# A change to a kernel

A Trainium2 kernel in Tile for eight cores. Each change is traced through the code before it is run; then its result is given, and at the end why.

## The inputs

From the reference program:

~~~python
D_MODEL = 1024
BATCH = 1
SEQ = 1024
DEPTH = 1
CHUNK = 64
GDN_HEADS = 4
GDN_HEAD_DIM = 128
GDN_WIDTH = GDN_HEADS * GDN_HEAD_DIM
GDN_CONV = 4
SWA_HEADS = 8
SWA_KV_HEADS = 2
SWA_HEAD_DIM = 64
SWA_WIDTH = SWA_HEADS * SWA_HEAD_DIM
SWA_KV_WIDTH = SWA_KV_HEADS * SWA_HEAD_DIM
SWA_WINDOW = 128
SWA_WIN_CHUNKS = SWA_WINDOW // CHUNK
MIX_WIDTH = GDN_WIDTH + SWA_WIDTH
IN_SIZES = (3 * GDN_WIDTH, GDN_WIDTH, GDN_HEADS, GDN_HEADS, SWA_WIDTH, SWA_KV_WIDTH, SWA_KV_WIDTH)
IN_WIDTH = 4 * GDN_WIDTH + 2 * GDN_HEADS + SWA_WIDTH + 2 * SWA_KV_WIDTH
PEER_HEADS = 8
PEER_N_KEYS = 128
PEER_N_EXPERTS = PEER_N_KEYS * PEER_N_KEYS
PEER_QUERY_DIM = 256
PEER_HALF = PEER_QUERY_DIM // 2
PEER_TOPK = 16
PEER_TOKEN_BLOCK = 128
DEEPNORM_ALPHA = (2.0 * DEPTH) ** 0.25
DEEPNORM_BETA = (8.0 * DEPTH) ** -0.25
LN_EPS = 1e-5
RMS_EPS = 1e-6
L2_EPS = 1e-6
kernel_name = 'hybrid_gdn_swa_sink_peer_deepnorm'
_drawn_inputs = setup_float32
def setup_float32(seed: int = 0) -> dict:
    key = jax.random.key(0)
    ks = jax.random.split(key, 18)
    f32 = jnp.float32
    L = DEPTH
    nrm = lambda k, shape, s: jax.random.normal(k, shape, f32) * s
    x = jax.random.normal(ks[0], (BATCH, SEQ, D_MODEL), f32)
    w_in = nrm(ks[1], (L, D_MODEL, IN_WIDTH), D_MODEL ** -0.5)
    gdn_conv_w = nrm(ks[2], (L, GDN_CONV, 3 * GDN_WIDTH), GDN_CONV ** -0.5)
    gdn_a_log = jnp.log(jax.random.uniform(ks[3], (L, GDN_HEADS), f32, 1.0, 16.0))
    dt = jnp.exp(jax.random.uniform(ks[4], (L, GDN_HEADS), f32, math.log(1e-3), math.log(1e-1)))
    gdn_dt_bias = dt + jnp.log(-jnp.expm1(-dt))
    gdn_norm_w = 1.0 + nrm(ks[5], (L, GDN_HEAD_DIM), 0.02)
    swa_sinks = nrm(ks[6], (L, SWA_HEADS), 0.5)
    w_out = nrm(ks[7], (L, MIX_WIDTH, D_MODEL), DEEPNORM_BETA * MIX_WIDTH ** -0.5)
    ln1_g = 1.0 + nrm(ks[8], (L, D_MODEL), 0.02)
    ln1_b = nrm(ks[9], (L, D_MODEL), 0.02)
    peer_wq = nrm(ks[10], (L, D_MODEL, PEER_HEADS * PEER_QUERY_DIM), D_MODEL ** -0.5)
    peer_k1 = nrm(ks[11], (L, PEER_HEADS, PEER_N_KEYS, PEER_HALF), PEER_HALF ** -0.5)
    peer_k2 = nrm(ks[12], (L, PEER_HEADS, PEER_N_KEYS, PEER_HALF), PEER_HALF ** -0.5)
    peer_u = nrm(ks[13], (L, PEER_N_EXPERTS, D_MODEL), D_MODEL ** -0.5)
    peer_v = nrm(ks[14], (L, PEER_N_EXPERTS, D_MODEL), DEEPNORM_BETA)
    ln2_g = 1.0 + nrm(ks[15], (L, D_MODEL), 0.02)
    ln2_b = nrm(ks[16], (L, D_MODEL), 0.02)
    return {'x': x, 'w_in': w_in, 'gdn_conv_w': gdn_conv_w, 'gdn_a_log': gdn_a_log,
            'gdn_dt_bias': gdn_dt_bias, 'gdn_norm_w': gdn_norm_w, 'swa_sinks': swa_sinks,
            'w_out': w_out, 'ln1_g': ln1_g, 'ln1_b': ln1_b, 'peer_wq': peer_wq,
            'peer_k1': peer_k1, 'peer_k2': peer_k2, 'peer_u': peer_u, 'peer_v': peer_v,
            'ln2_g': ln2_g, 'ln2_b': ln2_b}
def setup_float32(seed=0):
    import zlib
    import numpy as np
    out = dict(_drawn_inputs(seed))
    spreads = {}
    factors = {'gdn_norm_w': 3.111, 'swa_sinks': 8.0, 'ln2_g': 2.864, 'ln2_b': 2.858}
    for name, (base, spread) in spreads.items():
        noise = np.random.default_rng([zlib.crc32(name.encode()), seed]).standard_normal(out[name].shape)
        drawn = base * np.exp(spread * noise) if base else spread * noise
        out[name] = __import__('jax').numpy.asarray(drawn.astype(out[name].dtype))
    for name, factor in factors.items():
        out[name] = (out[name] * factor).astype(out[name].dtype)
    return out
def setup_inputs():
    return {k: jnp.asarray(v).astype(jnp.bfloat16) for k, v in setup_float32(0).items()}
~~~

## The kernel

This version passes the check below. Parts that the changes do not touch are left out, as marked.

~~~python
import math
from concourse import mybir
import concourse.bass as bass
F32 = mybir.dt.float32
BF = mybir.dt.bfloat16
I32 = mybir.dt.int32
A = mybir.AluOpType
AF = mybir.ActivationFunctionType
X = mybir.AxisListType.X
RG = [list(range(8))]
ALPHA = 2.0 ** 0.25
NEG = -1e30
STAGE = 9
KB = 1024
def input_shard_spec():
    ax = ("core_a", "core_b", "hbm")
    return {"peer_u": (None, ax, None), "peer_v": (None, ax, None)}
def bc(ap, n):
    return ap.unsqueeze(len(ap.shape)).to_broadcast([*ap.shape, n])
def kernel(tc, ins, outs):
    nc = tc.nc
    out = outs[0]
    V, S, G, P, SP = nc.vector, nc.scalar, nc.gpsimd, nc.tensor, nc.sync
    pid = nc.partition_id()
    def act(o, i, f, bias=None, scale=None, accum=None):
        kw = {}
        if bias is not None:
            kw["bias"] = bias
        if scale is not None:
            kw["scale"] = scale
        if accum is not None:
            kw["accum_out"] = accum
        return S.activation(o, i, f, **kw)
    with tc.sbuf_pool(name="big", bufs=1) as big, \
         tc.sbuf_pool(name="per", bufs=1) as per, \
         tc.psum_pool(name="ps", bufs=1) as psp:
        def bank(dt=F32):
            n = 512 if dt in (F32, I32) else 1024
            return psp.tile([128, n], dt, name="bank", tag="bank", bufs=8)
        def rsq(o, i, eps):
            n = i.shape[0]
            V.tensor_scalar(o, i, eps, None, op0=A.add)
            G.tensor_tensor(o, o, cst[0:n, 6:7].to_broadcast(list(o.shape)), op=A.pow)
        uT = big.tile([128, 8, 2048], BF, name="uT", offset=0)
        wcol = {}
        for nm_, off, n_ in (("k", 32, 512), ("v", 40, 512), ("z", 48, 512), ("q", 56, 512), ("s", 64, 768)):
            wcol[nm_] = big.tile([128, 8, n_], BF, name="w_" + nm_, offset=off * KB)
        uraw = [big.tile([128, 4, 1024], BF, name="uraw%d" % i, offset=(80 + 8 * i) * KB) for i in range(2)]
        diag = big.tile([128, 48, 128], BF, name="diag", offset=128 * KB)
        ident = per.tile([128, 128], BF, name="ident")
        identf = per.tile([128, 128], F32, name="identf")
        cst = per.tile([128, 8], F32, name="cst")
        hT = per.tile([128, 8, 128], BF, name="hT")
        kT = per.tile([128, 16, 128], BF, name="kT")
        iot = per.tile([128, 128, 16], BF, name="iot")
        iov = per.tile([128, 128], I32, name="iov")
        i16 = per.tile([128, 16, 16], BF, name="i16")
        pos = per.tile([128, 8, 50], I32, name="pos")
        with tc.sbuf_pool(name="front", bufs=1) as fr:
# ... lines 60 to 72 left out
            kraw = big.tile([128, 16, 128], BF, name="kraw", offset=76 * KB)
# ... lines 74 to 86 left out
            SP.dma_start(out=uraw[1][:], in_=ud[:, 4:8, :])
            ii = ft([128, 128], I32, name="ii", tag="ij", bufs=3)
            jj = ft([128, 128], I32, name="jj", tag="ij", bufs=3)
            xr = ft([128, 128], I32, name="xr", tag="ij", bufs=3)
            G.memset(identf[:], 0.0)
            G.affine_select(out=identf[:], in_=identf[:], pattern=[[-1, 128]], compare_op=A.not_equal, fill=1.0, base=0, channel_multiplier=1)
# ... lines 93 to 101 left out
            V.tensor_copy(ident[:], identf[:])
            ident_ = ident[:]
            onesf = ft([128, 128], F32, name="onesf")
            V.memset(onesf[:], 1.0)
# ... lines 106 to 109 left out
            minc = big.tile([128, 4, 128], BF, name="minc", offset=121 * KB)
# ... lines 111 to 117 left out
            flag = ft([128, 1], F32, name="flag")
            V.tensor_copy(flag[:], fsel[:, bass.ds(pid, 1)])
            onesb = ft([128, 1], BF, name="onesb")
            V.memset(onesb[:], 1.0)
            selr = [identf[0:4, r:r + 1].to_broadcast([4, 128]) for r in range(4)]
            ident4 = big.tile([128, 4, 128], BF, name="ident4", offset=143 * KB)
            V.tensor_tensor(xr[:], ii[:], jj[:], op=A.bitwise_xor)
            lev = big.tile([128, 7, 128], BF, name="lev", offset=112 * KB)
            for l in range(7):
                t = fr.tile([128, 128], I32, name="levt", bufs=2)
                V.tensor_scalar(t[:], xr[:], l, None, op0=A.logical_shift_right)
                V.tensor_scalar(lev[:, l, :], t[:], 1.0, None, op0=A.is_equal)
            V.tensor_copy(ident4[:], ident[:].unsqueeze(1).to_broadcast([128, 4, 128]))
            wrm = psp.tile([128, 512], F32, name="wrm", tag="bank", bufs=8)
            for i in range(16):
                P.matmul(wrm[:, 0:128], ident_, ident_, start=True, stop=True)
            xT = ft([128, 8, 192], BF, name="xT")
            xp = bank(BF)
            for k in range(8):
                P.transpose(xp[:, k * 128:(k + 1) * 128], x_own[:, k * 128:(k + 1) * 128], ident[:])
            V.tensor_copy(xT[:, 0:4, 64:192], xp[:, 0:512].rearrange("p (k t) -> p k t", k=4))
            act(xT[:, 4:8, 64:192], xp[:, 512:1024].rearrange("p (k t) -> p k t", k=4), AF.Copy)
            xp2 = bank(BF)
            for k in range(8):
                P.transpose(xp2[:, k * 64:(k + 1) * 64], x_halo[:, k * 128:(k + 1) * 128], ident[0:64, 0:64])
            V.tensor_scalar(xT[:, :, 0:64], xp2[:, 0:512].rearrange("p (k t) -> p k t", k=8), flag[:], None, op0=A.mult)
            vps = bank(BF)
            P.transpose(vps[:, 0:48], vrow[:], ident[0:48, 0:48])
            vT = ft([128, 64], F32, name="vT")
            V.tensor_copy(vT[:, 0:48], vps[:, 0:48])
            ms = tc.manual_schedule()
            ms.__enter__()
            def ev(w, o, i):
                if w:
                    act(o, i, AF.Copy)
                else:
                    V.tensor_copy(o, i)
            def mkdiag(t0, n0, n1):
                for i in range(n0, n1):
                    t, j = t0 + i // 4, i % 4
                    V.tensor_scalar(diag[:, t * 4 + j, :], ident[:], vT[:, j * 12 + t:j * 12 + t + 1], None, op0=A.mult)
            def silu2(o, src, nm):
                th = ft([128, 4, 128], F32, name="th" + nm, tag="e2")
                act(th[:], src, AF.Tanh, scale=0.5)
                V.scalar_tensor_tensor(o, th[:], 1.0, src, op0=A.add, op1=A.mult)
            pre = ft([128, 12, 131], BF, name="pre")
            kqv = {}
            def proj(nm, t0):
                pc = [bank(), bank()]
                for i in range(4):
                    for k in range(8):
                        P.matmul(pc[i // 2][:, (i % 2) * 131:(i % 2) * 131 + 131], wcol[nm][:, k, i * 128:(i + 1) * 128], xT[:, k, 61:192], start=(k == 0), stop=(k == 7))
                return pc
            def prev(nm, t0, pc, es):
                for i in range(2):
                    ev(es[i], pre[:, t0 + 2 * i:t0 + 2 * i + 2, :], pc[i][:, 0:262].rearrange("p (a b) -> p a b", a=2))
            def conv(nm, t0):
                cv = bank()
                for i in range(4):
                    t = t0 + i
                    for j in range(4):
                        P.matmul(cv[:, i * 128:(i + 1) * 128], diag[:, t * 4 + j, :], pre[:, t, j:j + 128], start=(j == 0), stop=(j == 3))
                r = ft([128, 4, 128], BF, name="c" + nm)
                silu2(r[:], cv[:].rearrange("p (a b) -> p a b", a=4), nm)
                kqv[nm] = r
            def sumsq(nm):
                c = kqv[nm]
                sq = ft([128, 4, 128], BF, name="sq", tag="sq")
                V.tensor_tensor(sq[:], c[:], c[:], op=A.mult)
                ps = bank()
                for h in range(4):
                    P.matmul(ps[:, h:h + 1], sq[:, h, :], onesb[:], start=True, stop=True)
                return ps
            pba = bank()
            for k in range(8):
                P.matmul(pba[:, 0:8], xT[:, k, 64:192], w_ba[:, k, :], start=(k == 0), stop=(k == 7))
            for i in range(24):
                P.matmul(wrm[:, 0:128], ident_, ident_, start=True, stop=True)
            mkdiag(4, 0, 4)
            vTb = ft([128, 48], BF, name="vTb")
            V.tensor_copy(vTb[:], vT[:, 0:48])
            y = ft([128, 8], F32, name="y")
            V.tensor_scalar(y[:, 0:4], pba[:, 0:4], -1.0, None, op0=A.mult)
            V.tensor_tensor(y[:, 4:8], pba[:, 4:8], small[:, 4:8], op=A.add)
            ab = ft([128, 8], F32, name="ab")
            V.scalar_tensor_tensor(ab[:], y[:], -1.0, y[:], op0=A.mult, op1=A.max)
            act(ab[:], ab[:], AF.Exp, scale=-1.0)
            ea = ft([128, 4], F32, name="ea")
# ... lines 206 to 208 left out
            for t0 in (8, 0):
                G.tensor_tensor(diag[:, t0 * 4:t0 * 4 + 16, :].rearrange("p (t j) c -> p t j c", t=4), ident[:].unsqueeze(1).unsqueeze(1).to_broadcast([128, 4, 4, 128]),
                                vTb[:].rearrange("p (j t) -> p t j", j=4)[:, t0:t0 + 4, :].unsqueeze(3).to_broadcast([128, 4, 4, 128]), op=A.mult)
            mkdiag(4, 4, 14)
            pck = proj("k", 4)
            sp = ft([128, 8], F32, name="sp")
            V.scalar_tensor_tensor(sp[:], y[:], 0.0, ab[:], op0=A.max, op1=A.add)
            g = ft([128, 4], F32, name="g")
            V.scalar_tensor_tensor(g[:], sp[:, 4:8], -1.0, ea[:], op0=A.mult, op1=A.mult)
            mkdiag(4, 14, 16)
            prev("k", 4, pck, (0, 1))
            pg = bank()
            P.matmul(pg[:, 0:4], triU[:], g[:], start=True, stop=True)
            P.matmul(pg[:, 4:8], onesf[:], g[:], start=True, stop=True)
            cat = ft([128, 5, 4], F32, name="cat")
            V.memset(cat[:, 2, :], 0.0)
# ... lines 225 to 239 left out
            pQ4 = pQ[:].rearrange("p (h i) -> p h i", h=4)
            P.matmul(pQ[:], ident_, minc[:].rearrange("p h i -> p (h i)"), start=True, stop=False)
            for h in range(4):
                P.matmul(pQ4[:, h, :], selr[h], rows[:], start=False, stop=(h == 3))
# ... lines 244 to 247 left out
            for h in range(4):
                P.matmul(pkk[:, h * 128:(h + 1) * 128], ck[:, h, :], ck[:, h, :], start=True, stop=True)
            pss = sumsq("k")
            ks = ft([128, 7, 4], F32, name="ks")
            V.tensor_scalar(ks[:, 0, :], pss[:, 0:4], 4e-6, None, op0=A.add)
            V.reciprocal(ks[:, 1, :], ks[:, 0, :])
            V.scalar_tensor_tensor(ks[:, 2, :], ks[:, 1, :], -1.0, ex[:, 1, :], op0=A.mult, op1=A.mult)
            ATn = ft([128, 4, 128], BF, name="ATn")
            for h in range(4):
                V.scalar_tensor_tensor(ATn[:, h, :], pkk[:, h * 128:(h + 1) * 128], ks[:, 2, h:h + 1], eQ[:, h, :], op0=A.mult, op1=A.mult)
            mlev = big.tile([128, 7, 4, 128], BF, name="mlev", offset=96 * KB)
            def mkl(l):
                V.tensor_tensor(mlev[:, l, :, :], ATn[:], lev[:, l, :].unsqueeze(1).to_broadcast([128, 4, 128]), op=A.mult)
            mkl(0)
            mkl(1)
            G.tensor_tensor(ks[:, 3, :], ks[:, 0, :], cst[:, 6:7].to_broadcast([128, 4]), op=A.pow)
            for l in range(2, 7):
                G.tensor_tensor(mlev[:, l, :, :], ATn[:], lev[:, l, :].unsqueeze(1).to_broadcast([128, 4, 128]), op=A.mult)
            pcv = proj("v", 8)
            prev("v", 8, pcv, (1, 1))
            for i in (2, 3):
                uraw.append(big.tile([128, 4, 1024], BF, name="uraw%d" % i, offset=(32 + 8 * (i % 2)) * KB))
# ... lines 270 to 279 left out
            fm1 = ft([128, 1], F32, name="fm1")
            G.tensor_scalar(fm1[:], flag[:], -1.0, None, op0=A.add)
            G.tensor_scalar(krow[:], krow[:], fm1[:], None, op0=A.mult)
            dg = big.tile([128, 4, 128], BF, name="dg", offset=140 * KB)
            def f_ks():
                V.tensor_scalar(ks[:, 5, :], ks[:, 2, :], -1.0, None, op0=A.mult)
                V.tensor_tensor(ks[:, 6, :], ex[:, 3, :], ks[:, 2, :], op=A.mult)
                V.scalar_tensor_tensor(ks[:, 4, :], ks[:, 0, :], 0.5, ks[:, 3, :], op0=A.mult, op1=A.mult)
                G.tensor_tensor(dg[:], ident4[:], bc(ex[:, 4, :], 128), op=A.mult)
            eq4 = ft([128, 4], F32, name="eq4")
            cq = ft([128, 4, 128], BF, name="cq")
# ... lines 291 to 294 left out
            def f_sq():
                psq = bank()
                for i in range(4):
                    for k in range(8):
                        P.matmul(psq[:, i * 128:(i + 1) * 128], wcol["s"][:, k, i * 128:(i + 1) * 128], xT[:, k, 64:192], start=(k == 0), stop=(k == 7))
                    if i == 3:
                        act(sqT[:], psq[:, 0:512].rearrange("p (a b) -> p a b", a=4), AF.Copy)
                    yield
# ... lines 303 to 320 left out
            qdT = big.tile([128, 4, 128], F32, name="qdT", offset=109 * KB)
            rhs = big.tile([128, 4, 2, 128], BF, name="rhs", offset=103 * KB)
            kd = big.tile([128, 4, 128], BF, name="kd", offset=111 * KB)
            def f_rhs():
# ... lines 325 to 328 left out
                for h in range(4):
                    P.transpose(ptk[:, h * 128:(h + 1) * 128], ck[:, h, :], ident_)
                tk = ptk[:, 0:512].rearrange("p (h d) -> p h d", h=4)
                yield
                V.tensor_tensor(rhs[:, :, 1, :], tk, bc(ex[:, 0, :], 128), op=A.mult)
                ptv = bank(BF)
                for h in range(4):
                    P.transpose(ptv[:, h * 128:(h + 1) * 128], kqv["v"][:, h, :], ident_)
                yield
                V.tensor_tensor(kd[:], tk, bc(ks[:, 6, :], 128), op=A.mult)
                for h in range(4):
                    act(rhs[:, h, 0, :], ptv[:, h * 128:(h + 1) * 128], AF.Copy, scale=ks[:, 4, h:h + 1])
                yield
                pR = bank()
                for h in range(4):
                    P.matmul(pR[:, h * 128:(h + 1) * 128], selr[h], rows[:], start=True, stop=True)
                act(eR[:], pR[:].rearrange("p (h i) -> p h i", h=4), AF.Exp)
                yield
            def utr(a, e):
                pu = bank(BF)
                for k in range(8):
                    P.transpose(pu[:, k * 128:(k + 1) * 128], uraw[a // 4][:, a % 4, k * 128:(k + 1) * 128], ident_)
                ev(e, uT[:, :, a * 128:(a + 1) * 128], pu[:].rearrange("p (k e) -> p k e", k=8))
            def f_kt():
                for a in range(2):
                    pu = bank(BF)
                    for k in range(8):
                        P.transpose(pu[:, k * 128:(k + 1) * 128], kraw[:, a * 8 + k, :], ident_)
                    ev(a, kT[:, a * 8:(a + 1) * 8, :], pu[:].rearrange("p (k e) -> p k e", k=8))
            import itertools
            fill = itertools.chain(f_rhs(), f_skv(), f_sq())
            XT, Xc = [None, None], [None, None]
            id2 = ident4[:, 0:2, :].rearrange("p h i -> p (h i)")
            G.iota(iot[:], pattern=[[1, 128], [0, 16]], base=0, channel_multiplier=0, allow_small_or_imprecise_dtypes=True)
            G.iota(iov[:], pattern=[[-1, 128]], base=127, channel_multiplier=0)
            G.iota(i16[:], pattern=[[0, 16], [1, 16]], base=0, channel_multiplier=0, allow_small_or_imprecise_dtypes=True)
            rowsij = [(0, 1, 16), (1, 1, 8), (2, 1, 5), (3, 1, 4), (4, 1, 3), (5, 3, 2), (8, 8, 1)]
            o = 0
            offs = []
            for i0, ni, nj in rowsij:
                offs.append(o)
                G.iota(pos[:, :, o:o + ni * nj].rearrange("p h (i j) -> p h i j", i=ni), pattern=[[0, 8], [16, ni], [1, nj]], base=16 * i0, channel_multiplier=0)
                o += ni * nj
            for hh in range(2):
                XT[hh] = fr.tile([128, 2, 128], BF, name="XT%d" % hh, bufs=2)
# ... lines 374 to 378 left out
                Xc[hh] = fr.tile([128, 2, 128], BF, name="X%d" % hh, bufs=2)
                act(Xc[hh][:], px[:, 0:256].rearrange("p (h i) -> p h i", h=2), AF.Copy)
            for l in range(1, 7):
                R = [None, None]
                for hh in range(2):
# ... lines 384 to 387 left out
                    R[hh] = fr.tile([128, 2, 128], BF, name="R%d" % hh, bufs=2)
                    ev(hh, R[hh][:], pr[:, 0:256].rearrange("p (h i) -> p h i", h=2))
                next(fill, None)
                for hh in range(2):
# ... lines 392 to 397 left out
                    if l < 6:
                        Xn = fr.tile([128, 2, 128], BF, name="X%d" % hh, bufs=2)
                        ev(hh, Xn[:], pn[:, 256:512].rearrange("p (h i) -> p h i", h=2))
                        Xc[hh] = Xn
                    XTn = fr.tile([128, 2, 128], BF, name="XT%d" % hh, bufs=2)
# ... lines 403 to 405 left out
            uw = big.tile([128, 4, 2, 128], BF, name="uw", offset=105 * KB)
            mb = big.tile([128, 4, 2, 128], BF, name="mb", offset=107 * KB)
# ... lines 408 to 422 left out
            mball = big.tile([128, 8, 1024], BF, name="mball", offset=112 * KB)
# ... lines 424 to 440 left out
            def scores(par):
                pS[par] = bank()
                o = pS[par][:]
                p0 = par * 64
                msk = (qrow[p0:p0 + 64, :], krow[p0:p0 + 64, :, :].rearrange("p a b -> p (a b)"))
                P.matmul(o, msk[0], msk[1], start=True, stop=False, skip_group_check=True)
                for m in range(4):
                    for c in range(2):
                        P.matmul(o[c * 64:c * 64 + 64, m * 128:(m + 1) * 128], sqT[p0:p0 + 64, m, c * 64:c * 64 + 64], skd[p0:p0 + 64, m // 2, c * 64:c * 64 + 128], start=False, stop=False, skip_group_check=True)
                P.matmul(o, msk[0], msk[1], start=False, stop=True, skip_group_check=True)
            def smax(par):
                V.tensor_reduce(mx[par][:], pS[par][:].rearrange("p (a b) -> p a b", a=4), axis=X, op=A.max)
                V.scalar_tensor_tensor(m2[par][:], mx[par][:], 0.125, snk[:, par, :], op0=A.mult, op1=A.max)
                V.tensor_scalar(nm[par][:], m2[par][:], -1.0, None, op0=A.mult)
                V.tensor_tensor(es[par][:], snk[:, par, :], m2[par][:], op=A.subtract)
            def sexp(par):
                for m in range(4):
                    act(pr_[par][:, m, :], pS[par][:, m * 128:(m + 1) * 128], AF.Exp, bias=nm[par][:, m:m + 1], scale=0.125, accum=ls[par][:, m:m + 1])
                act(es[par][:], es[par][:], AF.Exp)
            def snorm(par):
                V.tensor_tensor(ls[par][:], ls[par][:], es[par][:], op=A.add)
                V.reciprocal(ls[par][:], ls[par][:])
                G.tensor_tensor(pr_[par][:], pr_[par][:], bc(ls[par][:], 128), op=A.mult)
            pcq = proj("q", 0)
            prev("q", 0, pcq, (1, 0))
# ... lines 466 to 481 left out
            w_out = big.tile([128, 8, 1024], BF, name="w_out", offset=128 * KB)
            SP.dma_start(out=w_out[:], in_=ins["w_out"][0].rearrange("(k p) n -> p k n", p=128))
            wq = [None] * 4
            def ldwq(i, off):
                wq[i] = big.tile([128, 8, 512], BF, name="wq%d" % i, offset=off * KB)
                SP.dma_start(out=wq[i][:], in_=wqd[:, :, i * 512:(i + 1) * 512])
# ... lines 488 to 490 left out
            for h in range(4):
                P.matmul(pqk[:, h * 128:(h + 1) * 128], ck[:, h, :], cq[:, h, :], start=True, stop=True)
            G.tensor_tensor(qdT[:], eR[:], cq[:], op=A.mult)
            for h in range(4):
# ... lines 495 to 497 left out
            def g_rest():
                pss = sumsq("q")
                act(thz[:], pz[:].rearrange("p (h d) -> p h d", h=4), AF.Tanh, scale=0.5)
                V.tensor_scalar(eq4[:], pss[:, 0:4], 128e-6, 4 * 128e-12, op0=A.mult, op1=A.add)
                yield
                pqw = bank()
                for h in range(4):
                    P.matmul(pqw[:, h * 128:(h + 1) * 128], uw[:, h, 1, :], qkT[:, h, :], start=True, stop=True)
                V.tensor_tensor(qpT[:], qdT[:], pqw[:].rearrange("p (h i) -> p h i", h=4), op=A.subtract)
                yield
                for h in range(4):
                    if h % 2 == 0:
                        P.matmul(po[h // 2][:, 0:256], ident_, zb[:, 0:2, :].rearrange("p h t -> p (h t)"), start=True, stop=False)
                    P.matmul(po[h // 2][:, (h % 2) * 128:(h % 2) * 128 + 128], qkT[:, h, :], uw[:, h, 0, :], start=False, stop=False)
                ldwq(3, 104)
                yield
                ppt = [bank(BF), bank(BF)]
                for par in range(2):
                    for m in range(4):
                        P.transpose(ppt[par][:, m * 128:(m + 1) * 128], pr_[par][:, m, :], ident_)
                    ev(par, pT[par][:], ppt[par][:, 0:512].rearrange("p (a b) -> p a b", a=4))
                    yield
                V.scalar_tensor_tensor(zw[:], thz[:], 1.0, pz[:].rearrange("p (h d) -> p h d", h=4), op0=A.add, op1=A.mult)
                G.tensor_scalar(normb[:], normb[:], 0.5, None, op0=A.mult)
                G.tensor_tensor(zw[:], zw[:], normb[:].unsqueeze(1).to_broadcast([128, 4, 128]), op=A.mult)
                pO = [bank(), bank()]
                for par in range(2):
                    p0 = par * 64
                    for kv in range(2):
                        for c in range(2):
                            P.matmul(pO[par][p0:p0 + 64, :].rearrange("p (a b) -> p a b", a=4)[:, 2 * kv:2 * kv + 2, c * 64:c * 64 + 64], sv[:, c, kv * 64:kv * 64 + 64], pT[par][:, 2 * kv:2 * kv + 2, c * 64:c * 64 + 64], start=True, stop=True)
                    act(mixS[p0:p0 + 64, :, :], pO[par][p0:p0 + 64, :].rearrange("p (a b) -> p a b", a=4), AF.Copy)
                    yield
            thz = ft([128, 4, 128], F32, name="thz", tag="e2")
            rest = g_rest()
            Sall = big.tile([128, 8, 512], BF, name="Sall", offset=96 * KB)
# ... lines 534 to 536 left out
            for c in range(1, 7):
                for hh in range(2):
                    pc = bank()
                    P.matmul(pc[:, 0:256].rearrange("p (h d) -> p h d", h=2), ident_, mbv[:, c, 2 * hh:2 * hh + 2, 1, :], start=True, stop=False)
                    for i in range(2):
                        h = 2 * hh + i
# ... lines 543 to 551 left out
            def pmx(n):
                pm[n] = bank()
                for k in range(4):
                    P.matmul(pm[n][:], mixS[:, k, :], w_out[:, 4 + k, n * 512:(n + 1) * 512], start=(k == 0), stop=False)
                for k in range(4 * n, 4 * n + 4):
                    for w in range(2):
                        P.matmul(pm[n][:, (k % 4) * 128:(k % 4 + 1) * 128], xT[:, k, 64:192], idal[:, w, :], start=False, stop=False)
# ... lines 559 to 564 left out
            oss = ft([128, 4], F32, name="oss")
            osq = ft([128, 128], F32, name="osq", tag="osq", bufs=2)
            ozw = ft([128, 4, 128], F32, name="ozw", tag="e2")
            for hh in range(2):
                for i in range(2):
                    act(osq[:], po[hh][:, i * 128:(i + 1) * 128], AF.Square, scale=128.0 ** -0.5, accum=oss[:, 2 * hh + i:2 * hh + i + 1])
            for hh in (1, 0):
                V.tensor_tensor(ozw[:, 2 * hh:2 * hh + 2, :], po[hh][:, 0:256].rearrange("p (h d) -> p h d", h=2), zw[:, 2 * hh:2 * hh + 2, :], op=A.mult)
            V.tensor_tensor(oss[:], oss[:], eq4[:], op=A.add)
            G.tensor_tensor(oss[:], oss[:], cst[:, 6:7].to_broadcast([128, 4]), op=A.pow)
            utr(0, 1)
            utr(1, 0)
            ofin = ft([128, 4, 128], BF, name="ofin")
            pot = [bank(BF), bank(BF)]
            for h in (0, 2, 1, 3):
                if h < 2:
                    V.tensor_scalar(ofin[:, h, :], ozw[:, h, :], oss[:, h:h + 1], None, op0=A.mult)
                else:
                    act(ofin[:, h, :], ozw[:, h, :], AF.Copy, scale=oss[:, h:h + 1])
            for h in (0, 2, 1, 3):
                P.transpose(pot[h // 2][:, (h % 2) * 128:(h % 2) * 128 + 128], ofin[:, h, :], ident_)
            for hh in range(2):
                ev(hh, mixG[:, 2 * hh:2 * hh + 2, :], pot[hh][:, 0:256].rearrange("p (a b) -> p a b", a=2))
            utr(2, 1)
            utr(3, 0)
            z1 = big.tile([128, 1024], F32, name="z1", offset=136 * KB)
# ... lines 591 to 603 left out
            for k2 in range(2):
# ... lines 605 to 607 left out
                for i in range(4):
                    k = 4 * k2 + i
                    if k2:
                        act(hT[:, k, :], pht[:, i * 128:(i + 1) * 128], AF.Identity, bias=vT[:, 56 + k:57 + k], scale=vT[:, 48 + k:49 + k])
                    else:
                        V.tensor_scalar(hT[:, k, :], pht[:, i * 128:(i + 1) * 128], vT[:, 48 + k:49 + k], vT[:, 56 + k:57 + k], op0=A.mult, op1=A.add)
            zh = z1
            hTa = big.tile([128, 8, 8, 128], BF, name="hTa", offset=64 * KB)
# ... lines 616 to 622 left out
            if STAGE == 1:
# ... lines 624 to 627 left out
                return
        late_cm = tc.sbuf_pool(name="late", bufs=1)
        with late_cm as lt:
            lt_ = lt.tile
            ident_ = ident[:]
            ln2g = lt_([128, 1024], BF, name="ln2g")
            ln2b = lt_([128, 1024], BF, name="ln2b")
            ln1gb = big.tile([128, 2, 1024], BF, name="ln1gb", offset=56 * KB)
            SP.dma_start(out=ln1gb[:, 0, :], in_=ins["ln1_g"][0].partition_broadcast(128))
            SP.dma_start(out=ln1gb[:, 1, :], in_=ins["ln1_b"][0].partition_broadcast(128))
            SP.dma_start(out=ln2g[:], in_=ins["ln2_g"][0].partition_broadcast(128))
            SP.dma_start(out=ln2b[:], in_=ins["ln2_b"][0].partition_broadcast(128))
            hal = lt_([128, 1024], F32, name="hal")
            G.tensor_tensor(hal[:], zh[:], ln1gb[:, 0, :], op=A.mult)
            G.tensor_tensor(hal[:], hal[:], ln1gb[:, 1, :], op=A.add)
            G.tensor_scalar(hal[:], hal[:], ALPHA, None, op0=A.mult)
            qT = big.tile([128, 16, 128], BF, name="qT", offset=128 * KB)
            qL = big.tile([128, 16, 128], BF, name="qL", offset=132 * KB)
            s1p = big.tile([128, 16, 128], F32, name="s1p", offset=120 * KB)
            for b in range(4):
                pq = bank()
                for i in range(4):
                    m = 4 * b + i
                    for k in range(8):
                        P.matmul(pq[:, i * 128:(i + 1) * 128], wq[m // 4][:, k, (m % 4) * 128:(m % 4 + 1) * 128], hT[:, k, :], start=(k == 0), stop=(k == 7))
                src = pq[:].rearrange("p (a t) -> p a t", a=4)
                act(qT[:, 4 * b:4 * b + 4, :], src, AF.Copy)
                V.tensor_tensor(qL[:, 4 * b:4 * b + 4, :], src, qT[:, 4 * b:4 * b + 4, :], op=A.subtract)
            def utr2(a):
                pu = bank(BF)
                for k in range(8):
                    P.transpose(pu[:, k * 128:(k + 1) * 128], uraw[a // 4][:, a % 4, k * 128:(k + 1) * 128], ident_)
                act(uT[:, :, a * 128:(a + 1) * 128], pu[:].rearrange("p (k e) -> p k e", k=8), AF.Copy)
            gl = [None, None]
            def hblk(hf, a):
                if hf == 0 and a % 8 == 0:
                    gl[a // 8] = big.tile([128, 8, 8, 8, 16], BF, name="gl%d" % (a // 8), offset=(96 - 2 * a) * KB)
                ph = bank()
                for k in range(8):
                    P.matmul(ph[:], uT[:, k, a * 128:(a + 1) * 128], hTa[:, :, k, hf * 64:hf * 64 + 64].rearrange("p s (j t) -> p j s t", j=4), start=(k == 0), stop=(k == 7))
                act(gl[a // 8][:, a % 8, hf * 4:hf * 4 + 4, :, :].rearrange("p j s t -> p (j s t)"), ph[:], AF.Gelu)
            for a in range(8, 12):
                utr2(a)
            mr = big.tile([128, 4, 128], F32, name="mr", offset=48 * KB)
            t16 = big.tile([128, 16, 16], F32, name="t16", offset=50 * KB)
            for b in range(4):
                pq = bank()
                for i in range(4):
                    m = 4 * b + i
                    P.matmul(pq[:, i * 128:(i + 1) * 128], qT[:, m, :], kT[:, (m % 2) * 8 + m // 2, :], start=True, stop=False)
                    P.matmul(pq[:, i * 128:(i + 1) * 128], qL[:, m, :], kT[:, (m % 2) * 8 + m // 2, :], start=False, stop=True)
                V.tensor_copy(s1p[:, 4 * b:4 * b + 4, :], pq[:].rearrange("p (a t) -> p a t", a=4))
                si = s1p[:, 4 * b:4 * b + 4, :].bitcast(I32)
                V.tensor_scalar(si, si, -128, None, op0=A.bitwise_and)
                V.tensor_tensor(si, si, iov[:].unsqueeze(1).to_broadcast([128, 4, 128]), op=A.bitwise_or)
                for i in range(4):
                    m = 4 * b + i
                    V.max(t16[:, m, 0:8], s1p[:, m, :])
                    V.match_replace(mr[:, i, :], t16[:, m, 0:8], s1p[:, m, :], -3e38)
                    V.max(t16[:, m, 8:16], mr[:, i, :])
            ixi = big.tile([128, 16, 16], I32, name="ixi", offset=51 * KB)
            V.tensor_scalar(ixi[:], t16[:].bitcast(I32), 127, None, op0=A.bitwise_and)
            ixf = lt_([128, 16, 16], BF, name="ixf")
            V.tensor_scalar(ixf[:], ixi[:], -1.0, 127.0, op0=A.mult, op1=A.add)
            vt = big.tile([128, 16, 1024], BF, name="vt", offset=112 * KB)
            SP.dma_start(out=vt[:], in_=ins["peer_v"][0].rearrange("(a p) d -> p a d", p=128))
            cand = big.tile([128, 8, 50], F32, name="cand", offset=52 * KB)
            tv = t16[:].rearrange("p (h two) r -> p h two r", two=2)
            for (i0, ni, nj), o in zip(rowsij, offs):
                V.tensor_tensor(cand[:, :, o:o + ni * nj].rearrange("p h (i j) -> p h i j", i=ni),
                                tv[:, :, 0, i0:i0 + ni].unsqueeze(3).to_broadcast([128, 8, ni, nj]),
                                tv[:, :, 1, 0:nj].unsqueeze(2).to_broadcast([128, 8, ni, nj]), op=A.add)
            ci = cand[:].bitcast(I32)
            V.tensor_scalar(ci, ci, -256, None, op0=A.bitwise_and)
            V.tensor_tensor(ci, ci, pos[:], op=A.bitwise_or)
            c16 = lt_([128, 8, 16], F32, name="c16")
            mr2 = lt_([128, 2, 50], F32, name="mr2")
            for h in range(8):
                V.max(c16[:, h, 0:8], cand[:, h, :])
                V.match_replace(mr2[:, h % 2, :], c16[:, h, 0:8], cand[:, h, :], -3e38)
                V.max(c16[:, h, 8:16], mr2[:, h % 2, :])
            ii_ = lt_([128, 2, 128], I32, name="ii_")
            cc_i = c16[:].rearrange("p h r -> p (h r)").bitcast(I32)
            V.tensor_scalar(ii_[:, 0, :], cc_i, 4, 15, op0=A.logical_shift_right, op1=A.bitwise_and)
            V.tensor_scalar(ii_[:, 1, :], cc_i, 15, None, op0=A.bitwise_and)
            ijf = lt_([128, 2, 8, 16], BF, name="ijf")
            V.tensor_copy(ijf[:].rearrange("p a h r -> p a (h r)"), ii_[:])
            V.tensor_scalar(cc_i, cc_i, -256, None, op0=A.bitwise_and)
            ge = lt_([128, 8, 16], F32, name="ge")
            V.tensor_tensor(ge[:], c16[:], c16[:, :, 0:1].to_broadcast([128, 8, 16]), op=A.subtract)
            for a in range(10):
                if a < 4:
                    utr2(12 + a)
                hblk(0, a)
            act(ge[:], ge[:], AF.Exp)
            gs = lt_([128, 8], F32, name="gs")
            V.tensor_reduce(gs[:], ge[:], axis=X, op=A.add)
            V.reciprocal(gs[:], gs[:])
            kin = lt_([128, 3, 128], BF, name="kin")
            V.tensor_tensor(kin[:, 2, :].rearrange("p (h r) -> p h r", h=8), ge[:], bc(gs[:], 16), op=A.mult)
            eq = big.tile([128, 8, 16, 16], BF, name="eq", offset=56 * KB)
            pr2 = big.tile([128, 8, 16, 16], BF, name="pr2", offset=60 * KB)
            ixv = ixf[:].rearrange("p (h two) r -> p h two r", two=2)
            for w in range(2):
                for h in range(8):
                    V.tensor_tensor(eq[:, h, :, :], bc(ijf[:, w, h, :], 16), i16[:], op=A.is_equal)
                    V.tensor_tensor(pr2[:, h, :, :], eq[:, h, :, :], ixv[:, h, w, :].unsqueeze(1).to_broadcast([128, 16, 16]), op=A.mult)
                nif = lt.tile([128, 128], F32, name="nif", bufs=2)
                V.tensor_reduce(nif[:], pr2[:].rearrange("p h r i -> p (h r) i"), axis=X, op=A.add)
                V.tensor_copy(kin[:, w, :], nif[:])
            for a in range(10, 16):
                hblk(0, a)
            pk = bank(BF)
            for w in range(3):
                P.transpose(pk[:, w * 128:(w + 1) * 128], kin[:, w, :], ident_)
            kix = lt_([128, 3, 128], BF, name="kix")
            V.tensor_copy(kix[:], pk[:, 0:384].rearrange("p (w t) -> p w t", w=3))
            Gr = big.tile([128, 4, 8, 512], BF, name="Gr", offset=32 * KB)
            for q in range(4):
                Gs = lt.tile([128, 128, 32], BF, name="Gs", bufs=2)
                for b2 in range(2):
                    t0 = q * 32 + b2 * 16
                    oh1 = lt.tile([128, 128, 16], BF, name="oh1", bufs=2)
                    oh2 = lt.tile([128, 128, 16], BF, name="oh2", bufs=2)
                    kb = lambda w: kix[:, w, t0:t0 + 16].unsqueeze(1).to_broadcast([128, 128, 16])
                    V.tensor_tensor(oh1[:], iot[:], kb(0), op=A.is_equal)
                    V.tensor_tensor(oh2[:], iot[:], kb(1), op=A.is_equal)
                    V.tensor_tensor(oh2[:], oh2[:], kb(2), op=A.mult)
                    hblk(1, 4 * q + 2 * b2)
                    hblk(1, 4 * q + 2 * b2 + 1)
                    for t4 in range(4):
                        pg = bank()
                        for t in range(4):
                            P.matmul(pg[:, t * 128:(t + 1) * 128], oh2[:, :, t4 * 4 + t], oh1[:, :, t4 * 4 + t], start=True, stop=True)
                        c0 = b2 * 16 + t4 * 4
                        act(Gs[:, :, c0:c0 + 4].rearrange("p n t -> p t n"), pg[:].rearrange("p (t n) -> p t n", t=4), AF.Copy)
                with tc.collective(replica_groups=RG, shared_outs=[Gr[:, q, :, :]], sems=1, stream="g") as cc:
                    inc = cc.remote_dma_broadcast_einops(Gr[:, q, :, :], Gs[:].rearrange("p (s a) t -> p s (a t)", s=8), remote_sem=cc.sems[0], rearrange="R P S F -> S P R F")
                    cc.wait_inc(cc.sems[0], inc, acquire=[Gr[:, q, :, :]])
            def gate(q):
                for a in range(16):
                    d = gl[a // 8][:, a % 8, 2 * q:2 * q + 2, :, :]
                    V.tensor_tensor(d, d, Gr[:, q, :, a * 32:a * 32 + 32].rearrange("p s (j t) -> p j s t", j=2), op=A.mult)
            fin = big.tile([128, 8, 1024], BF, name="fin", offset=0)
            yr = big.tile([128, 1024], BF, name="yr", offset=16 * KB)
            fo = big.tile([128, 1024], BF, name="fo", offset=18 * KB)
            z2 = big.tile([128, 1024], F32, name="z2", offset=20 * KB)
            ybs = [big.tile([128, 1024], BF, name="yb%d" % i, offset=(24 + 2 * i) * KB) for i in range(4)]
            st2 = lt_([128, 2, 6], F32, name="st2")
            mv2 = lt_([128, 2], F32, name="mv2")
            rs2 = lt_([128, 2], F32, name="rs2")
            ov = out[0].rearrange("(r p) f -> p r f", p=128)
            yv = lambda a, j: gl[a // 8][:, a % 8, j, :, :].rearrange("p s t -> p (s t)")
            def norm2(g):
                gsl = slice(32 * g, 32 * g + 32)
                for n in range(2):
                    c = slice(n * 512, (n + 1) * 512)
                    V.tensor_tensor(z2[gsl, c], hal[gsl, c], yr[gsl, c], op=A.add)
                    V.bn_stats(st2[gsl, n, :], z2[gsl, c])
                V.bn_aggr(mv2[gsl, :], st2[gsl, :, :].rearrange("p a b -> p (a b)"))
                act(rs2[gsl, 0:1], mv2[gsl, 1:2], AF.Sqrt, bias=cst[gsl, 1:2])
                V.reciprocal(rs2[gsl, 0:1], rs2[gsl, 0:1])
                V.scalar_tensor_tensor(rs2[gsl, 1:2], mv2[gsl, 0:1], -1.0, rs2[gsl, 0:1], op0=A.mult, op1=A.mult)
                act(z2[gsl, 512:1024], z2[gsl, 512:1024], AF.Identity, bias=rs2[gsl, 1:2], scale=rs2[gsl, 0:1])
                V.scalar_tensor_tensor(z2[gsl, 0:512], z2[gsl, 0:512], mv2[gsl, 0:1], ln2g[gsl, 0:512], op0=A.subtract, op1=A.mult)
                V.scalar_tensor_tensor(fo[gsl, 0:512], z2[gsl, 0:512], rs2[gsl, 0:1], ln2b[gsl, 0:512], op0=A.mult, op1=A.add)
                V.tensor_tensor(z2[gsl, 512:1024], z2[gsl, 512:1024], ln2g[gsl, 512:1024], op=A.mult)
                V.tensor_tensor(fo[gsl, 512:1024], z2[gsl, 512:1024], ln2b[gsl, 512:1024], op=A.add)
                with tc.collective(replica_groups=RG, shared_outs=[fin[gsl, :, :]], sems=1, stream="f") as cc:
                    inc = cc.remote_dma_broadcast_einops(fin[gsl, :, :], fo[gsl, :], remote_sem=cc.sems[0], repeat="R p f -> S p R f")
# ... lines 798 to 800 left out
            gate(1)
            if True:
                for j in range(8):
                    py = [bank(), bank()]
# ... lines 805 to 810 left out
                    with tc.collective(replica_groups=RG, shared_outs=[yr[rows, :]], shared_ins=[yb[:]], sems=1, stream="y") as cc:
                        inc = cc.remote_dma_broadcast_einops(yr[rows, :], yb[:], remote_sem=cc.sems[0], reduce="R (S p) n -> S p n", op=A.add)
                        cc.wait_inc(cc.sems[0], inc, acquire=[yr[rows, :]], acquire_for_writing=[yb[:]])
                    if j < 2:
# ... lines 815 to 820 left out
~~~

## The check

Each version is built for the chip and then run in the instruction-level simulator with its race detector on. The run must end, and the outputs must be finite and agree with the reference within bounds. A version can fail by a data race, a semaphore race, a deadlock, NaN or inf, wrong values, a read of memory that it has not written, or a refusal by the build. The simulator fills memory that was never written with NaN and refuses most reads of bytes that still belong to an earlier tile. Tile gives a tile its slot at its first write; tiles of one tag take their slots in the order in which the code first writes them, while other ready work may be reordered; a deadlock over slots is found when the kernel is built. The race detector takes semaphore waits and drains, with what follows from them, as order. Queue order serves between TensorE's matmuls and transposes, except in the row-tile case below; on another engine it does not order a compute instruction's write after an earlier compute instruction's read, whatever the distance. It also counts as data races, when nothing orders them, two engines on one PSUM bank and 32-partition quadrant, reads included; two matmuls from different row tiles of one tiling mode into one bank and quadrant; and two Pool instructions in which different Q7 cores both read or both write the same 16 partitions, the cores being counted from each operand's start partition. A wait on an engine's compute instruction covers its earlier compute instructions. Most reads of SBUF or PSUM bytes last written under another tensor's name are refused, padding included.

## Change 1, to the kernel above

~~~diff
--- before.py
+++ after.py
@@ -145,6 +145,8 @@
             P.transpose(vps[:, 0:48], vrow[:], ident[0:48, 0:48])
             vT = ft([128, 64], F32, name="vT")
             V.tensor_copy(vT[:, 0:48], vps[:, 0:48])
+            for i in range(10):
+                P.matmul(wrm[:, 0:128], ident_, ident_, start=True, stop=True)
             ms = tc.manual_schedule()
             ms.__enter__()
             def ev(w, o, i):
@@ -676,15 +678,13 @@
                     m = 4 * b + i
                     P.matmul(pq[:, i * 128:(i + 1) * 128], qT[:, m, :], kT[:, (m % 2) * 8 + m // 2, :], start=True, stop=False)
                     P.matmul(pq[:, i * 128:(i + 1) * 128], qL[:, m, :], kT[:, (m % 2) * 8 + m // 2, :], start=False, stop=True)
-                V.tensor_copy(s1p[:, 4 * b:4 * b + 4, :], pq[:].rearrange("p (a t) -> p a t", a=4))
-                si = s1p[:, 4 * b:4 * b + 4, :].bitcast(I32)
-                V.tensor_scalar(si, si, -128, None, op0=A.bitwise_and)
-                V.tensor_tensor(si, si, iov[:].unsqueeze(1).to_broadcast([128, 4, 128]), op=A.bitwise_or)
+                V.scalar_tensor_tensor(s1p[:, 4 * b:4 * b + 4, :].bitcast(I32), pq[:].bitcast(I32).rearrange("p (a t) -> p a t", a=4), -128, iov[:].unsqueeze(1).to_broadcast([128, 4, 128]), op0=A.bitwise_and, op1=A.bitwise_or)
+                for m in range(4 * b, 4 * b + 4):
+                    V.max(t16[:, m, 0:8], s1p[:, m, :])
                 for i in range(4):
-                    m = 4 * b + i
-                    V.max(t16[:, m, 0:8], s1p[:, m, :])
-                    V.match_replace(mr[:, i, :], t16[:, m, 0:8], s1p[:, m, :], -3e38)
-                    V.max(t16[:, m, 8:16], mr[:, i, :])
+                    V.match_replace(mr[:, i, :], t16[:, 4 * b + i, 0:8], s1p[:, 4 * b + i, :], -3e38)
+                for i in range(4):
+                    V.max(t16[:, 4 * b + i, 8:16], mr[:, i, :])
             ixi = big.tile([128, 16, 16], I32, name="ixi", offset=51 * KB)
             V.tensor_scalar(ixi[:], t16[:].bitcast(I32), 127, None, op0=A.bitwise_and)
             ixf = lt_([128, 16, 16], BF, name="ixf")
@@ -698,14 +698,15 @@
                                 tv[:, :, 0, i0:i0 + ni].unsqueeze(3).to_broadcast([128, 8, ni, nj]),
                                 tv[:, :, 1, 0:nj].unsqueeze(2).to_broadcast([128, 8, ni, nj]), op=A.add)
             ci = cand[:].bitcast(I32)
-            V.tensor_scalar(ci, ci, -256, None, op0=A.bitwise_and)
-            V.tensor_tensor(ci, ci, pos[:], op=A.bitwise_or)
+            V.scalar_tensor_tensor(ci, ci, -256, pos[:], op0=A.bitwise_and, op1=A.bitwise_or)
             c16 = lt_([128, 8, 16], F32, name="c16")
-            mr2 = lt_([128, 2, 50], F32, name="mr2")
+            mr2 = lt_([128, 8, 50], F32, name="mr2")
             for h in range(8):
                 V.max(c16[:, h, 0:8], cand[:, h, :])
-                V.match_replace(mr2[:, h % 2, :], c16[:, h, 0:8], cand[:, h, :], -3e38)
-                V.max(c16[:, h, 8:16], mr2[:, h % 2, :])
+            for h in range(8):
+                V.match_replace(mr2[:, h, :], c16[:, h, 0:8], cand[:, h, :], -3e38)
+            for h in range(8):
+                V.max(c16[:, h, 8:16], mr2[:, h, :])
             ii_ = lt_([128, 2, 128], I32, name="ii_")
             cc_i = c16[:].rearrange("p h r -> p (h r)").bitcast(I32)
             V.tensor_scalar(ii_[:, 0, :], cc_i, 4, 15, op0=A.logical_shift_right, op1=A.bitwise_and)
@@ -721,22 +722,26 @@
                 hblk(0, a)
             act(ge[:], ge[:], AF.Exp)
             gs = lt_([128, 8], F32, name="gs")
+            kin = lt_([128, 3, 128], BF, name="kin")
+            eq = [big.tile([128, 8, 16, 16], BF, name="eq0", offset=56 * KB), big.tile([128, 8, 16, 16], BF, name="eq1", offset=60 * KB)]
+            ixv = ixf[:].rearrange("p (h two) r -> p h two r", two=2)
+            for h in range(8):
+                G.tensor_tensor(eq[1][:, h, :, :], bc(ijf[:, 1, h, :], 16), i16[:], op=A.is_equal)
+            for h in range(8):
+                V.tensor_tensor(eq[0][:, h, :, :], bc(ijf[:, 0, h, :], 16), i16[:], op=A.is_equal)
+            nif = lt_([128, 2, 128], F32, name="nif")
+            for w in range(2):
+                for h in range(8):
+                    V.tensor_tensor(eq[w][:, h, :, :], eq[w][:, h, :, :], ixv[:, h, w, :].unsqueeze(1).to_broadcast([128, 16, 16]), op=A.mult)
+                V.tensor_reduce(nif[:, w, :], eq[w][:].rearrange("p h r i -> p (h r) i"), axis=X, op=A.add)
+            V.tensor_copy(kin[:, 0:2, :], nif[:])
             V.tensor_reduce(gs[:], ge[:], axis=X, op=A.add)
             V.reciprocal(gs[:], gs[:])
-            kin = lt_([128, 3, 128], BF, name="kin")
             V.tensor_tensor(kin[:, 2, :].rearrange("p (h r) -> p h r", h=8), ge[:], bc(gs[:], 16), op=A.mult)
-            eq = big.tile([128, 8, 16, 16], BF, name="eq", offset=56 * KB)
-            pr2 = big.tile([128, 8, 16, 16], BF, name="pr2", offset=60 * KB)
-            ixv = ixf[:].rearrange("p (h two) r -> p h two r", two=2)
-            for w in range(2):
-                for h in range(8):
-                    V.tensor_tensor(eq[:, h, :, :], bc(ijf[:, w, h, :], 16), i16[:], op=A.is_equal)
-                    V.tensor_tensor(pr2[:, h, :, :], eq[:, h, :, :], ixv[:, h, w, :].unsqueeze(1).to_broadcast([128, 16, 16]), op=A.mult)
-                nif = lt.tile([128, 128], F32, name="nif", bufs=2)
-                V.tensor_reduce(nif[:], pr2[:].rearrange("p h r i -> p (h r) i"), axis=X, op=A.add)
-                V.tensor_copy(kin[:, w, :], nif[:])
             for a in range(10, 16):
                 hblk(0, a)
+            hblk(1, 0)
+            hblk(1, 1)
             pk = bank(BF)
             for w in range(3):
                 P.transpose(pk[:, w * 128:(w + 1) * 128], kin[:, w, :], ident_)
@@ -753,8 +758,9 @@
                     V.tensor_tensor(oh1[:], iot[:], kb(0), op=A.is_equal)
                     V.tensor_tensor(oh2[:], iot[:], kb(1), op=A.is_equal)
                     V.tensor_tensor(oh2[:], oh2[:], kb(2), op=A.mult)
-                    hblk(1, 4 * q + 2 * b2)
-                    hblk(1, 4 * q + 2 * b2 + 1)
+                    gi = 2 * q + b2
+                    for a in range(2 + gi * 7 // 4, 2 + (gi + 1) * 7 // 4):
+                        hblk(1, a)
                     for t4 in range(4):
                         pg = bank()
                         for t in range(4):
~~~

### Trace

1. The hunks in order.
 - Hunk 1: ten more matmuls into `wrm[:, 0:128]` before `ms.__enter__()`. They touch the PSUM tag `bank`.
 - Hunk 2: copy, and, or become one `scalar_tensor_tensor` from `pq` (PSUM) and `iov` into `s1p`. The max / match_replace / max sequence is regrouped over `t16` and `mr`.
 - Hunk 3: the same fusion on `cand` with `pos`. `mr2` grows from 2 to 8 rows, and the loops are split.
 - Hunk 4: `eq`/`pr2` become `eq[0]`/`eq[1]`, with `eq[1]` filled by Pool. The multiply is in place, `nif` becomes one tile, the `kin` writes move, and two `hblk(1, ·)` calls come before `pk`.
 - Hunk 5: the remaining `hblk(1, a)` calls are spread over `gi` = 0..7.

2. Hunk 1. Does `wrm` still own its bank? It is first written by 16 earlier matmuls, and 24 more follow after `mkdiag`'s definition, so the tile is live across the new place. `xp`, `xp2` and `vps` are separate tiles of the eight-slot tag. Each new matmul has `start=True` over 128 columns, all are on TensorE with one full tile, and queue order serves there. The operand `ident_` is written by `V.tensor_copy(ident[:], identf[:])` long before.

3. Hunk 2, operands. `pq[:]` is [128,512] fp32; the bitcast to I32 keeps 512, and the rearrange gives [128,4,128]. `iov` broadcasts to [128,4,128]; the output is the same shape in SBUF. Only one tensor input is in PSUM, which the Trainium skill's PSUM page requires of VectorE. Both tensors start at partition 0, so no quadrant difference arises.

4. Are the values the same? Before: copy fp32, and with -128, or with `iov`. Now: (`pq` & -128) | `iov`, on the same bits. Could the and convert the PSUM word numerically? The skill's page on DVE scalar operands says that in bit-vector mode the stream passes raw bits, that AND and OR are exact on 32 bits, and that an immediate is a raw pattern. Both ops are bitwise, so the mode is consistent. How the builder encodes Python `-128` for this instruction is not printed; the old `tensor_scalar` gave it the same integer. The Trainium skill does not say how that builder call encodes it. This remains a risk, not a finding.

5. Hunk 2, order. For b=0: four maxes write `t16[:, 0..3, 0:8]`, four match_replaces write `mr[:, 0..3, :]`, four maxes write `t16[:, 0..3, 8:16]`. For b=2, m runs 8..11, and `4 * b + i` gives the same. For b=3, it is 12..15. `mr` rows are reused at the next b, a write after VectorE reads; queue order alone would not serve, but the accesses are under one tile name whose history Tile records, so it emits the wait. The removed copy also released `pq`; now the fused instruction is its reader, so the slot frees there. The reuse of `m` as a loop name harms nothing: later reads set it anew.

6. Hunk 3. `ci` is in and out at identical addresses, an elementwise op with two SBUF inputs, so no 2-port splitting applies. `pos` is [128,8,50] I32, like `ci`, filled by seven iotas whose counts are 16+8+5+4+3+6+8 = 50. `mr2[:, h, :]` for h=0, 4, 7 each has its writer in the second loop before its reader in the third.

7. Space, in bytes per partition. `big` ends at 144 KiB (`vt` 112+32): 147456. `per`: 256+512+32+2048+4096+4096+512+512+1600 = 13664. Late: `ln2g`, `ln2b`, `hal` 8192; `ixf`, `c16` 1024; `mr2` 1600; `ii_` 1024; `ijf`, `ge` 1024; `gs` 32; `kin` 768; `nif` 1024; `kix` 768; `Gs` 16384; `oh1`, `oh2` 16384; small statistics about 96. That is 48320. The sum is 209440, against about 208 KiB. About 3.5 KiB remains; the growth is only about 1200, since the old `nif` had two 512-byte slots. The left-out late lines show no tile here, and nothing printed exceeds the limit.

8. Hunk 4, bytes. `eq[0]` is 4096 bytes at 56..60 KiB, `eq[1]` at 60..64, the places of the old `eq` and `pr2`. `ln1gb` also lay at 56..60; its readers are the two Pool ops on `hal`, and the first write of `eq[0]` on VectorE must wait for its release. That release depends on `hal`, issued far earlier, so no cycle. `eq[1]` lies beside it. `Gr` covers 32..64 KiB and comes after, so it waits for the reads of both.

9. Is Pool legal, and is it ordered? `bc(ijf[:, 1, h, :], 16)` and `i16` are BF in SBUF, and no PSUM is involved. Eight Pool instructions write disjoint h slices from partition 0, so each Q7 core keeps its own 16 partitions. VectorE's multiply of `eq[1][:, h]` reads what Pool wrote under the same name; Tile adds a cross-engine wait. `ijf` is produced by a VectorE copy well before, and Pool does not feed that copy.

10. In-place multiply: `eq[w][:, h]` times `ixv[:, h, w, :]` broadcast over r, the old product. w=0 uses `ijf[:, 0]`, w=1 uses `ijf[:, 1]`. The reduce over i gives 128 values into fp32 `nif[:, w, :]`; the copy fills `kin[:, 0:2, :]` of [128,2,128]. `kin[:, 2, :]` follows the `gs` reduce and reciprocal, so all three rows are written before the transposes to `pk`.

11. Could queue order deadlock? ACT runs the `ge` Exp after Gelus of `hblk(0, 0..9)`, and VectorE's `gs` reduce waits for that. TensorE then runs `hblk(0, 10..15)` and `hblk(1, 0..1)`; each needs a bank freed by an ACT Copy or Gelu that reads only its own bank. Then `pk` waits for `kin`. None of the VectorE or Pool work before `kin` waits for `pk` or a later bank. The graph points forward.

12. Hunk 5 by hand: gi=0 → a=2; 1 → 3,4; 2 → 5,6; 3 → 7,8; 4 → 9; 5 → 10,11; 6 → 12,13; 7 → 14,15. With 0 and 1, each of 0..15 occurs once. `gl` tiles are made at hf=0, a=0 and 8, both earlier. `hf=1` writes j 4..7; `gate(2)` and `gate(3)` can read only those, and the printed first gate is `gate(1)` after the loop. `hTa` is filled by left-out lines, but `hblk(0, a)` reads its other half earlier and Tile tracks the halves.

13. Weighing. No step reaches a race, an unwritten read, a missing index or a cycle. The riskiest new access is the bitwise `scalar_tensor_tensor` on the PSUM view with immediate -128; the raw-bit rule and the single PSUM input support it, while its immediate encoding is unseen. A failure there would be a build refusal or wrong values. The forecast is that the version passes.

Verdict before the run: it passes the check (chance of passing: 77 in 100).

### Result

The version was refused by the build.

~~~text
AssertionError: tensor_tensor on nc.gpsimd: is_equal with in0 dt.bfloat16, in1 dt.bfloat16 and out dt.bfloat16 has no Pool-engine datapath: with a floating-point out the Pool engine runs only pow, or add, subtract and mult on floating-point inputs (neuron-cc: NCC_IBIR766 "the Pool engine only supports pow/add/subtract/mult for float TensorTensor", or NCC_IXCG966 / NCC_IXCG083 when in0 is a 32- or 64-bit integer); use nc.vector.tensor_tensor
~~~

## Trying a fix

The message names a tensor_tensor on nc.gpsimd with is_equal, whose in0, in1 and out are all bfloat16. The one printed line of that form is the added `G.tensor_tensor(eq[1][:, h, :, :], bc(ijf[:, 1, h, :], 16), i16[:], op=A.is_equal)`; `eq[1]`, `ijf` and `i16` are BF tiles. With a floating-point output Pool runs only pow, add, subtract and mult, so the call is refused at h=0. Before the change VectorE did this comparison. Step 9 checked memory and partitions, not the operation. A repair can put the comparison on VectorE, as the message proposes. To keep half of the pair's work on Pool, the multiply of `eq[1]` by `ixv` can move there: it is mult on bfloat16, a form Pool already runs for `diag`. No other printed Pool tensor_tensor uses a comparison.

~~~diff
--- before.py
+++ after.py
@@ -727,5 +727,5 @@
             ixv = ixf[:].rearrange("p (h two) r -> p h two r", two=2)
             for h in range(8):
-                G.tensor_tensor(eq[1][:, h, :, :], bc(ijf[:, 1, h, :], 16), i16[:], op=A.is_equal)
+                V.tensor_tensor(eq[1][:, h, :, :], bc(ijf[:, 1, h, :], 16), i16[:], op=A.is_equal)
             for h in range(8):
                 V.tensor_tensor(eq[0][:, h, :, :], bc(ijf[:, 0, h, :], 16), i16[:], op=A.is_equal)
@@ -733,5 +733,5 @@
             for w in range(2):
                 for h in range(8):
-                    V.tensor_tensor(eq[w][:, h, :, :], eq[w][:, h, :, :], ixv[:, h, w, :].unsqueeze(1).to_broadcast([128, 16, 16]), op=A.mult)
+                    (G if w else V).tensor_tensor(eq[w][:, h, :, :], eq[w][:, h, :, :], ixv[:, h, w, :].unsqueeze(1).to_broadcast([128, 16, 16]), op=A.mult)
                 V.tensor_reduce(nif[:, w, :], eq[w][:].rearrange("p h r i -> p (h r) i"), axis=X, op=A.add)
             V.tensor_copy(kin[:, 0:2, :], nif[:])
~~~

Both comparisons now run on VectorE, and Pool keeps only a floating-point mult. Products of 0 or 1 with indices up to 127 are exact in bfloat16. Tile orders VectorE's writes of `eq[1]`, Pool's eight in-place products and VectorE's reduce through the one tile; each Pool operand starts at partition 0, and no Pool operand waits on a later result. No space is added. The remaining risk is a later refusal or wrong values from the fused bitwise instructions, whose calls precede the refused one. Chance of passing: 84 in 100.

The patched version passed the check.

The run confirms that the build accepts the patched version and that its outputs agree with the reference; it was not run on a chip. The patch cures the fault. It gives up the Pool comparison of `eq[1]` and its possible overlap with VectorE's comparison of `eq[0]`, but moves eight in-place multiplies to Pool. Those are eight of the 32 comparisons and products on `eq[0]` and `eq[1]`, so the words "half of the pair's work" above hold for the multiplies alone. No other printed line needs the same repair. The other hunks were not tested alone.

## Why change 1 failed

The deciding rule comes from the build's message: the operation and the dtypes together decide whether Pool can run a `tensor_tensor`. A comparison with a floating-point output is outside what it runs, wherever the operands lie. No order, count or address plays a part.

Before the change, both comparisons were issued as `V.tensor_tensor(eq[:, h, :, :], ...)`, so the Pool rule never applied to them.

On a chip. The build refuses this version, so no program exists and nothing reaches a chip.

The trace in hindsight. Step 9 went wrong. It asks "Is Pool legal, and is it ordered?" and answers with dtype, memory and cores: "in SBUF, and no PSUM is involved". The legality of the memory stood in for the legality of the operation. Its closing words, "Pool does not feed that copy", hold only for the copy's direct input: `pos`, filled by Pool iotas issued far earlier, reaches `ijf` through `cand`, `c16` and `ii_`. That slip played no part in the refusal.

The printed code gave a hint, though not proof: each Pool `tensor_tensor` shown in the kernel before the change uses `mult`, `add` or `pow`, while the `is_equal` comparisons of two tensors are on `V`. `A.is_equal` on `G` was therefore a new pairing of operation and engine.

Step 13 named the bitwise `scalar_tensor_tensor` with `-128` as the riskiest access. The patched version keeps that line, and passes. The step's forecast that this version passes was wrong, because it took over the legality judged in step 9. In step 7, "about 96" bytes for the small statistics is too low: `st2`, `mv2` and `rs2` take 64, 32 and 32 bytes when each is padded to 32. The sum becomes 209472, still under the limit, so this had no effect.

To carry over. When a change moves a `tensor_tensor` from VectorE to Pool, check the operation together with the output dtype: with a floating-point out, Pool takes only `pow`, or add, subtract and mult on floating-point inputs, so a comparison such as `is_equal` is refused.
